# A change to a kernel

A Trainium2 kernel in Tile for eight cores. Each change is traced through the code before it is run; then its result is given, and at the end why.

## The inputs

From the reference program:

~~~python
D_MODEL = 1024
BATCH = 1
SEQ = 1024
DEPTH = 1
CHUNK = 64
N_MEM = 256
HGRN_HEADS = 4
HGRN_DK = 128
HGRN_DV = 128
HGRN_QK = HGRN_HEADS * HGRN_DK
HGRN_WIDTH = HGRN_HEADS * HGRN_DV
SB_HEADS = 8
SB_HEAD_DIM = 64
SB_WIDTH = SB_HEADS * SB_HEAD_DIM
SB_BLOCK = 128
XATTN_HEADS = 4
XATTN_HEAD_DIM = D_MODEL // XATTN_HEADS
D_FF = ((8 * D_MODEL // 3 + 255) // 256) * 256
EPS = 1e-6
IN_SIZES = (HGRN_QK, HGRN_QK, HGRN_WIDTH, HGRN_WIDTH, SB_WIDTH, SB_WIDTH, SB_WIDTH)
IN_OFFSETS = tuple(int(v) for v in np.cumsum(IN_SIZES)[:-1])
D_IN = int(sum(IN_SIZES))
kernel_name = 'hybrid_hgrn2_stickbreaking_xattn_block'
_drawn_inputs = setup_float32
def setup_float32(seed: int = 0) -> dict:
    key = jax.random.key(0)
    ks = jax.random.split(key, 20)
    def w(k, shape, fan_in):
        return jax.random.normal(k, shape, jnp.float32) * fan_in ** -0.5
    def gain(k, shape):
        return 1.0 + 0.02 * jax.random.normal(k, shape, jnp.float32)
    return dict(
        x=jax.random.normal(ks[0], (BATCH, SEQ, D_MODEL), jnp.float32),
        mem=jax.random.normal(ks[1], (BATCH, N_MEM, D_MODEL), jnp.float32),
        g_mix=gain(ks[2], (DEPTH, D_MODEL)),
        w_in=w(ks[3], (DEPTH, D_MODEL, D_IN), D_MODEL),
        lb_table=0.5 * jax.random.normal(ks[4], (DEPTH + 1, HGRN_QK), jnp.float32),
        g_hgrn=gain(ks[5], (DEPTH, HGRN_WIDTH)),
        w_gate=w(ks[6], (DEPTH, D_MODEL, 2 * D_MODEL), D_MODEL),
        w_proj_a=w(ks[7], (DEPTH, HGRN_WIDTH, D_MODEL), HGRN_WIDTH),
        w_proj_b=w(ks[8], (DEPTH, SB_WIDTH, D_MODEL), SB_WIDTH),
        w_out=w(ks[9], (DEPTH, D_MODEL, D_MODEL), D_MODEL),
        g_xattn=gain(ks[10], (DEPTH, D_MODEL)),
        g_mem=gain(ks[11], (DEPTH, D_MODEL)),
        w_xq=w(ks[12], (DEPTH, D_MODEL, D_MODEL), D_MODEL),
        w_xkv=w(ks[13], (DEPTH, D_MODEL, 2 * D_MODEL), D_MODEL),
        w_xo=w(ks[14], (DEPTH, D_MODEL, D_MODEL), D_MODEL),
        g_ffn=gain(ks[15], (DEPTH, D_MODEL)),
        w_ffn_in=w(ks[16], (DEPTH, D_MODEL, 2 * D_FF), D_MODEL),
        w_ffn_out=w(ks[17], (DEPTH, D_FF, D_MODEL), D_FF),
        g_final=gain(ks[18], (D_MODEL,)),
    )
def setup_float32(seed=0):
    import zlib
    import numpy as np
    out = dict(_drawn_inputs(seed))
    spreads = {}
    factors = {'g_mix': 4.231,
     'lb_table': 2.915,
     'g_hgrn': 8.0,
     'g_xattn': 8.0,
     'g_mem': 8.0,
     'g_ffn': 14.431,
     'g_final': 8.453}
    for name, (base, spread) in spreads.items():
        noise = np.random.default_rng([zlib.crc32(name.encode()), seed]).standard_normal(out[name].shape)
        drawn = base * np.exp(spread * noise) if base else spread * noise
        out[name] = __import__('jax').numpy.asarray(drawn.astype(out[name].dtype))
    for name, factor in factors.items():
        out[name] = (out[name] * factor).astype(out[name].dtype)
    return out
def setup_inputs():
    return {k: jnp.asarray(v).astype(jnp.bfloat16) for k, v in setup_float32(0).items()}
~~~

## The kernel

This version passes the check below. Parts that the changes do not touch are left out, as marked.

~~~python
import numpy as np
import ml_dtypes
from concourse import mybir
import concourse.bass as bass
from concourse.libnrt import PhysicalAddress, get_dma_mask_from_physical, logical_to_physical_core_id
BF = mybir.dt.bfloat16
HF = mybir.dt.float16
F32 = mybir.dt.float32
U16 = mybir.dt.uint16
AF = mybir.ActivationFunctionType
ALU = mybir.AluOpType
AX = mybir.AxisListType
RG = [list(range(8))]
EPS = 1e-6
CORES = ("core_a", "core_b", "hbm")
def input_shard_spec():
    return {"w_gate": (None, None, CORES)}
def _consts():
    i = np.arange(128)
    eye = (i[:, None] == i[None, :]).astype(np.float32)
    later = -(i[:, None] >= i[None, :]).astype(np.float32)
    neg = -np.ones((128, 128), np.float32)
    pos = np.ones((128, 128), np.float32)
    strict = (i[:, None] < i[None, :]).astype(np.float32)
    fill = np.where(strict > 0, 0.0, -60000.0)
    cb = np.concatenate([eye, later, neg, pos, strict, fill], axis=1).astype(np.float16)
    ib = eye.astype(ml_dtypes.bfloat16)
    masks = []
    for m in (64, 32, 16, 8, 4, 2, 1):
        s, t = i[:, None], i[None, :]
        masks.append((s // (2 * m) == t // (2 * m)) & (s % (2 * m) < m) & (t % (2 * m) >= m))
    masks.append(i[:, None] == i[None, :])
    cm = np.concatenate(masks, axis=1).astype(np.uint16)
    return cb, cm, ib
def kernel(tc, ins, outs):
    nc = tc.nc
    sync_dep = mybir.DependencyInfo(mybir.DependencyClass.Sync, mybir.DependencyReason.DATA)
    order_dep = mybir.DependencyInfo(mybir.DependencyClass.NoSync, mybir.DependencyReason.DATA)
    V, S, G, T = nc.vector, nc.scalar, nc.gpsimd, nc.tensor
    pid = nc.partition_id()
    half = pid // 4
    head = pid % 4
    cb_np, cm_np, ib_np = _consts()
    cb_d = nc.inline_tensor(cb_np, name="cb_table")
    cm_d = nc.inline_tensor(cm_np, name="cm_table")
    ib_d = nc.inline_tensor(ib_np, name="ib_table")
    window = []
    def load(out, in_, eng=None, depth=4):
        d = (eng or nc.sync).dma_start(out=out, in_=in_)
        if len(window) >= depth:
            tc.add_manual_dep(d.ins, window[-depth].ins.name, sync_dep, reason="prefetch window")
        window.append(d)
        return d
    def after(a, b):
        tc.add_manual_dep(a.ins, b.ins.name, order_dep, reason="order")
        return a
    with (
        tc.sbuf_pool(name="wts", bufs=1) as wp,
        tc.sbuf_pool(name="keep", bufs=1) as kp,
        tc.psum_pool(name="ps", bufs=3) as pp,
        tc.psum_pool(name="pz", bufs=5) as pq,
    ):
        rot = tc.sbuf_pool(name="rot", bufs=2)
        rp = rot.__enter__()
        def bank():
            return pp.tile([128, 512], F32, name="bank", tag="bank")
        def zbank():
            return pq.tile([128, 512], F32, name="zbank", tag="z")
        tables = []
        def table(*prev):
            t = S.preload_act_table_set("natural_log_exp_and_others")
            for p in prev:
                after(t, p)
            tables.append(t)
        def after_table(a):
            return after(a, tables[-1])
        table()
        def at(name, shape, dt, off):
            return wp.tile(shape, dt, name=name, offset=off)
        def c4(ap):
            return ap.rearrange("p (c t) -> p c t", t=128)
        x_sb = []
        xin = ins["x"][0]
        wi = ins["w_in"][0].rearrange("(k p) n -> p k n", p=128)
        def load_x(j):
            t = at("x%d" % j, [128, 1024], BF, 2048 * j)
            load(t[:], xin[j * 128:(j + 1) * 128, :], depth=8)
            x_sb.append(t)
        def load_rows(w, nm, step):
            v = ins[nm][0].rearrange("(k p) n -> p k n", p=128)
            for k in range(0, v.shape[1], step):
                load(w[:, k:k + step, :], v[:, k:k + step, :])
        cb = kp.tile([128, 768], HF, name="cb")
        ident, later, neg, _, strict, fill = (cb[:, i * 128:(i + 1) * 128] for i in range(6))
        idb = kp.tile([128, 128], BF, name="idb")
        gr = kp.tile([34, 128], BF, name="gr")
        nc.scalar.dma_start(out=idb[:], in_=ib_d[:])
        load_x(0)
        for i, nm in enumerate(("g_mix", "g_xattn", "g_mem", "g_ffn")):
            nc.scalar.dma_start(out=gr[8 * i:8 * i + 8, :], in_=ins[nm][0].rearrange("(k p) -> k p", p=128))
        nc.scalar.dma_start(out=gr[32:34, :], in_=ins["lb_table"][:, bass.ds(nc.scalar.partition_id() % 4 * 128, 128)])
        for j in range(1, 4):
            load_x(j)
        ws = at("ws", [128, 8, 192], BF, 32768)
        for i in range(3):
            load(ws[:, :, i * 64:(i + 1) * 64], wi[:, :, bass.ds(pid * 64 + (2048 + 512 * i), 64)], depth=8)
        for j in range(4, 8):
            load_x(j)
        nc.sync.dma_start(out=cb[:], in_=cb_d[:])
        wh = [at("wh%d" % i, [128, 8, 128], BF, 38912 + 2048 * i) for i in range(4)]
        mem_sb = at("mem_sb", [128, 2, 1024], BF, 63488)
        w_kv = at("w_kv", [128, 8, 2, 128], BF, 67584)
        for i, c0 in enumerate((512, 0, 1536, 1024)):
            load(wh[i][:], wi[:, :, bass.ds(head * 128 + c0, 128)])
        wg = at("wg", [128, 8, 256], BF, 55296)
        load(wg[:], ins["w_gate"][0].rearrange("(k p) n -> p k n", p=128))
        ghb = kp.tile([128, 128], BF, name="ghb")
        load(ghb[:], ins["g_hgrn"][0:1, bass.ds(head * 128, 128)].to_broadcast([128, 128]))
        cm = kp.tile([128, 1024], U16, name="cm")
        load(cm[:], cm_d[:])
        load(mem_sb[:], ins["mem"][0].rearrange("(a p) d -> p a d", p=128))
        wkv_v = ins["w_xkv"][0].rearrange("(k p) (b n) -> p k b n", p=128, b=2)
        for b in range(2):
            load(w_kv[:, :, b, :], wkv_v[:, :, b, bass.ds(pid * 128, 128)])
        x_own = kp.tile([128, 1024], BF, name="x_own", tag="t2")
        load(x_own[:], xin[bass.ds(pid * 128, 128), :])
        w_pa = at("w_pa", [128, 4, 1024], BF, 122880)
        w_pb = at("w_pb", [128, 4, 1024], BF, 131072)
        load_rows(w_pa, "w_proj_a", 1)
        load_rows(w_pb, "w_proj_b", 1)
        eps = kp.tile([128, 1], F32, name="eps")
        V.memset(eps[:], EPS)
        ones32 = kp.tile([128, 128], F32, name="ones32")
        V.memset(ones32[:], 1.0)
        pos_t = kp.tile([128, 128], HF, name="pos_t")
        V.memset(pos_t[:], 1.0)
        pos = pos_t[:]
        zo = kp.tile([128, 2], F32, name="zo")
        V.memset(zo[:, 0:1], 0.0)
        V.memset(zo[:, 1:2], 1.0)
        jm = kp.tile([128, 1], F32, name="jm")
        V.tensor_copy(jm[:], zo[:, bass.ds(half, 1)])
        ss = kp.tile([128, 10], F32, name="ss")
        rs = kp.tile([128, 10], F32, name="rs")
        V.memset(ss[:], 0.0)
        gain = kp.tile([128, 34], F32, name="gain")
        g_mix, g_xat, g_mem, g_ffn = (gain[:, 8 * i:8 * i + 8] for i in range(4))
        lbm = kp.tile([128, 1], F32, name="lbm")
        lbe = kp.tile([128, 2], F32, name="lbe")
        lbs = kp.tile([128, 1], F32, name="lbs")
        lb2 = kp.tile([128, 2], F32, name="lb2")
        nom = kp.tile([128, 1], F32, name="nom")
        gx16 = kp.tile([128, 8], F32, name="gx16")
        rs_own = kp.tile([128, 4], F32, name="rs_own")
        lb0, lb1 = lb2[:, 0:1], lb2[:, 1:2]
        def exchange(dst, src, pattern, repeat=False, stream=None):
            with tc.collective(replica_groups=RG, shared_outs=[dst], sems=1, stream=stream) as cc:
                (recv,) = cc.sems
                kw = {"repeat": pattern} if repeat else {"rearrange": pattern}
                inc = cc.remote_dma_broadcast_einops(dst, src, remote_sem=recv, **kw)
                cc.wait_inc(recv, inc, acquire=[dst])
        A2A = "R p S f -> S p R f"
        ALL = "R p f -> S p R f"
        hT = at("hT", [128, 8, 1024], BF, 16384)
        ws2 = at("ws2", [128, 8, 192], HF, 35840)
        wh2 = [at("wh2_%d" % i, [128, 8, 128], HF, 47104 + 2048 * i) for i in range(4)]
        wg2 = at("wg2", [128, 8, 256], HF, 59392)
# ... lines 168 to 170 left out
        vv = at("vv", [128, 8, 64], HF, 76288)
        def scaled(dst, src, eng, g=None):
            g = g_mix if g is None else g
            eng.tensor_tensor(dst, src, g.unsqueeze(2).to_broadcast(list(dst.shape)), op=ALU.mult)
        def turn(j):
            for g2 in range(2):
                tp = (pp if g2 else pq).tile([128, 4, 128], BF, name="tp", tag="bank" if g2 else "z")
                for k in range(4):
                    T.transpose(tp[:, k, :], x_sb[j][:, (g2 * 4 + k) * 128:(g2 * 4 + k + 1) * 128], idb[:])
                dst = hT[:, g2 * 4:g2 * 4 + 4, j * 128:(j + 1) * 128]
                if g2 == 0:
                    V.tensor_copy(dst, tp[:])
                else:
                    S.activation(dst, tp[:], AF.Copy)
        gram = [None, None]
        def squares(j):
            if j >= 4:
                sq = rp.tile([128, 1024], BF, name="sq", tag="hx")
                S.activation(sq[:], x_sb[j][:], AF.Square, accum_out=ss[:, j:j + 1])
                return
            if j % 4 == 0:
                gram[j // 4] = pp.tile([128, 4, 128], F32, name="gram", tag="bank")
            g_ = gram[j // 4][:, j % 4, :]
            t = slice(j * 128, j * 128 + 128)
            for k in range(8):
                T.matmul(g_, hT[:, k, t], hT[:, k, t], start=(k == 0), stop=(k == 7))
            gd = rp.tile([128, 128], F32, name="gd", tag="sqc")
            V.scalar_tensor_tensor(gd[:], g_, 1.0, idb[:], op0=ALU.mult, op1=ALU.mult, accum_out=ss[:, j:j + 1])
        dgs = {}
        def rs_a(h4):
            c = slice(h4 * 4, h4 * 4 + 4)
            after_table(S.activation(rs[:, c], ss[:, c], AF.Ln, scale=1.0 / 1024, bias=eps[:]))
            r_ = S.activation(rs[:, c], rs[:, c], AF.Exp, scale=-0.5)
            dgs[h4] = rp.tile([128, 4, 128], HF, name="dg", tag="ma")
            V.tensor_tensor(dgs[h4][:], idb[:].unsqueeze(1).to_broadcast([128, 4, 128]),
                            rs[:, c].unsqueeze(2).to_broadcast([128, 4, 128]), op=ALU.mult)
            return r_
        def rs_b(h4):
            rb = bank()
            T.matmul(rb[:], pos, dgs[h4][:].rearrange("p a t -> p (a t)"), start=True, stop=True)
            S.activation(rsb[:, h4 * 512:h4 * 512 + 512], rb[:], AF.Copy)
        def sb_qk(hf):
            c = slice(hf * 512, hf * 512 + 512)
            qk = zbank()
            for k in range(8):
                T.matmul(qk[:], ws2[:, k, 0:128], hT[:, k, c], start=(k == 0), stop=(k == 7))
            return qk
        def qk_out(hf, qk):
            c = slice(hf * 512, hf * 512 + 512)
            V.scalar_tensor_tensor(qT[:, c], qk[0:64, :], 0.125, rsb[0:64, c], op0=ALU.mult, op1=ALU.mult)
            V.tensor_tensor(kT[:, c], qk[64:128, :], rsb[64:128, c], op=ALU.mult)
        def sb_v(hf):
            vb = zbank()
            for j in range(4):
                for k in range(8):
                    T.matmul(vb[:, j * 64:(j + 1) * 64], hT[:, k, (hf * 4 + j) * 128:(hf * 4 + j + 1) * 128],
                             ws2[:, k, 128:192], start=(k == 0), stop=(k == 7))
            return vb
        def v_out(hf, vb):
            V.tensor_tensor(vv[:, hf * 4:hf * 4 + 4, :], vb[:, 0:256].rearrange("p (j d) -> p j d", d=64),
                            rs[:, hf * 4:hf * 4 + 4].unsqueeze(2).to_broadcast([128, 4, 64]), op=ALU.mult)
        snd_g = kp.tile([128, 8, 2, 128], HF, name="snd_g", tag="x2")
        gbs = {}
        def gates(hf, i):
            gb = gbs[hf, i] = bank()
            for k in range(8):
                T.matmul(gb[:], wg2[:, k, i * 128:(i + 1) * 128], hT[:, k, hf * 512:hf * 512 + 512],
                         start=(k == 0), stop=(k == 7))
        def gates_out(hf, i):
            S.activation(snd_g[:, hf * 4:hf * 4 + 4, i, :], c4(gbs[hf, i][:]), AF.Copy)
        EN = mybir.EngineType
        hand = tc.manual_schedule(engines={EN.PE, EN.Activation, EN.DVE})
        hand.__enter__()
        turn(0)
        turn(1)
        turn(2)
        squares(0)
        turn(3)
        squares(1)
        gp = pq.tile([128, 34], BF, name="gp", tag="z")
        T.transpose(gp[:], gr[:], idb[0:34, 0:34])
        V.tensor_copy(gain[:], gp[:])
        scaled(ws2[:, 0:4, :], ws[:, 0:4, :], G, g_mix[:, 0:4])
        squares(2)
        scaled(ws2[:, 4:8, :], ws[:, 4:8, :], V, g_mix[:, 4:8])
        squares(3)
        rs_a(0)
        qk0 = sb_qk(0)
        squares(4)
        rs_b(0)
        turn(4)
        squares(5)
        vb0 = sb_v(0)
        turn(5)
        qk_out(0, qk0)
        squares(6)
        turn(6)
        squares(7)
        v_out(0, vb0)
        turn(7)
        last_rs = rs_a(1)
        scaled(wh2[0][:], wh[0][:], G)
        qk1 = sb_qk(1)
        rs_b(1)
        vb1 = sb_v(1)
        qk_out(1, qk1)
        V.tensor_tensor(lbm[:], gain[:, 32:33], gain[:, 33:34], op=ALU.max)
        V.tensor_scalar(lbe[:], gain[:, 32:34], lbm[:], None, op0=ALU.subtract)
        lbx = after_table(S.activation(lbe[:], lbe[:], AF.Exp, accum_out=lbs[:]))
        scaled(wh2[1][:], wh[1][:], V)
        v_out(1, vb1)
        V.tensor_copy(rs_own[:], rs[:, bass.ds(half * 4, 4)])
        V.reciprocal(lbs[:], lbs[:])
        V.tensor_scalar_mul(lb2[:], lbe[:], lbs[:])
        V.tensor_scalar_mul(nom[:], lb2[:, 1:2], -1.0)
        scaled(wh2[2][:], wh[2][:], G)
        scaled(wg2[:, 0:4, :], wg[:, 0:4, :], G, g_mix[:, 0:4])
        V.tensor_scalar_mul(gx16[:], g_xat, 1.0 / 16)
        fp, qp, gq = bank(), bank(), bank()
        def h_cols(dst, i):
            for k in range(8):
                T.matmul(dst[:], wh2[i][:, k, :], hT[:, k, bass.ds(half * 512, 512)], start=(k == 0), stop=(k == 7))
        def h_rows(dst, i):
            for c in range(4):
                for k in range(8):
                    T.matmul(dst[:, c * 128:(c + 1) * 128], hT[:, k, bass.ds(half * 512 + c * 128, 128)], wh2[i][:, k, :],
                             start=(k == 0), stop=(k == 7))
        fs = at("fs", [128, 512], F32, 100864)
# ... lines 299 to 307 left out
        gs = at("gs", [128, 4, 128], HF, 114176)
        rsb_own = rsb[:, bass.ds(half * 512, 512)]
        own4 = rs_own[:].unsqueeze(2).to_broadcast([128, 4, 128])
        pieces = []
# ... lines 312 to 314 left out
        for kb in range(7, -1, -1):
            for hf in (1, 0):
                q0, q1 = max(512 * hf, 128 * kb), 512 * hf + 512
                if q0 < q1:
                    order.append((kb, hf, q0, q1))
        ofs = [77312, 86528]
        def soft(fn, *deps):
            for d_ in (last_rs, lbx):
                after(fn, d_)
            softs.append(fn)
        def piece(n):
            kb, hf, q0, q1 = order[n]
            W = q1 - q0
# ... lines 328 to 340 left out
        def running(n):
            kb, hf, q0, q1, W, diag, lbf, old = pieces[n]
            if old is None or kb == 0:
                return
            t = sums[n]
            o0 = old[1] - q0
            V.tensor_tensor(t[:, o0:W], lbf[:, o0:W], old[0][:], op=ALU.add)
            if o0:
                V.tensor_copy(t[:, 0:o0], lbf[:, 0:o0])
        sums = {}
        def piece_(n):
            piece(n)
            sums[n] = tot[order[n][1]][0] if order[n][0] > 0 else None
# ... lines 354 to 378 left out
        A = at("A", [128, 4, 128], HF, 12288)
# ... lines 380 to 389 left out
        def t_f32(name):
            return wp.tile([128, 512], F32, name=name, tag="dl", bufs=5, offset=36864)
        def t_hf(name):
            return wp.tile([128, 512], HF, name=name, tag="el", bufs=5, offset=2048)
        dvs, evs, zts, sps = {}, {}, {}, {}
        MS = (64, 32, 16, 8, 4, 2, 1, 0)
        def pairs(ap, m):
            return c4(ap).rearrange("p c (n two m) -> p c n two m", two=2, m=m)
        def diffs(li, E):
            m = MS[li]
            dvs[li] = t_f32("dv")
            b5 = b[:].rearrange("p (n two m) -> p n two m", two=2, m=m)
            d5 = dvs[li][:].rearrange("p (n two m) -> p n two m", two=2, m=m)
            ref = b5[:, :, 0, m - 1:m].to_broadcast([128, 256 // m, m])
            E.tensor_tensor(d5[:, :, 0, :], ref, b5[:, :, 0, :], op=ALU.subtract)
            E.tensor_tensor(d5[:, :, 1, :], b5[:, :, 1, :], ref, op=ALU.subtract)
        def decays(li):
            evs[li] = t_hf("ev")
            after_table(S.activation(evs[li][:], dvs[li][:], AF.Exp))
        def operands(li):
            m = MS[li]
            zts[li] = wp.tile([128, 512], HF, name="zt", tag="zt", bufs=2, offset=13312)
            for i0, o in ((0, kh), (1, qh)):
                V.tensor_tensor(pairs(zts[li][:], m)[:, :, :, i0, :], pairs(evs[li][:], m)[:, :, :, i0, :],
                                o[:].rearrange("p c (n two m) -> p c n two m", two=2, m=m)[:, :, :, i0, :], op=ALU.mult)
        def level(li):
            sps[li] = bank()
            for c in range(4):
                cc_ = slice(c * 128, (c + 1) * 128)
                l_, r_ = (zts[li][:, cc_], zts[li][:, cc_]) if MS[li] else (kh[:, c, :], qh[:, c, :])
                T.matmul(sps[li][:, cc_], l_, r_, start=True, stop=True)
        def keep_level(li):
            mk = cm[:, li * 128:(li + 1) * 128].unsqueeze(1).to_broadcast([128, 4, 128])
            V.copy_predicated(A[:], mk, c4(sps[li][:]))
# ... lines 424 to 427 left out
        def logits(n):
            kb, hf, q0, q1, W, diag, lbf, old = pieces[n]
            pz = pzs[n] = zbank()
            T.matmul(pz[:, 0:W], kT[:, kb * 128:(kb + 1) * 128], qT[:, q0:q1], start=True, stop=False)
            if old is not None:
                T.matmul(pz[:, old[1] - q0:W], neg, old[0][:], start=False, stop=False, skip_group_check=True)
            if diag:
                T.matmul(pz[:, 0:128], ident, fill, start=False, stop=False, skip_group_check=True)
            T.matmul(pz[:, 0:W], later, lbf[:], start=False, stop=True)
        def weights(n):
            W = pieces[n][4]
            aws[n] = wp.tile([128, 512], HF, name="aw", tag="aw", bufs=2, offset=119136)
            exps.append(after_table(S.activation(aws[n][:, 0:W], pzs[n][:, 0:W], AF.Exp)))
        def values(n):
            kb, hf, q0, q1, W, diag, lbf, old = pieces[n]
            T.matmul(oacc[hf][0:64, q0 - 512 * hf:q1 - 512 * hf], vv[:, kb, :], aws[n][:, 0:W],
                     start=first[hf], stop=(kb == 0), skip_group_check=True)
            first[hf] = False
# ... lines 446 to 480 left out
        tk2 = pp.tile([128, 4, 128], HF, name="tk2", tag="bank")
# ... lines 482 to 540 left out
        keep_level(5)
        V.tensor_scalar_mul(stb[0][:], rcv_st[:, bass.ds(head, 1), :].rearrange("p a t -> p (a t)"), jm[:])
        for c in range(1, 4):
            V.scalar_tensor_tensor(stb[c][:], stb[0][:], pre[:, c - 1:c], st[c - 1][:], op0=ALU.mult, op1=ALU.add)
# ... lines 545 to 548 left out
        keep_level(7)
        ob = bank()
        for c in range(4):
            T.matmul(ob[:, c * 128:(c + 1) * 128], qb[:, c, :], stb[c][:], start=(c == 0), stop=False,
                     skip_group_check=True)
        for c in range(4):
            T.matmul(ob[:, c * 128:(c + 1) * 128], A[:, c, :], vh[:, c, :], start=False, stop=(c == 3),
                     skip_group_check=True)
        gates_out(1, 0)
        oss = kp.tile([128, 4], F32, name="oss")
        ors = kp.tile([128, 4], F32, name="ors")
        for c in range(4):
            osq = rp.tile([128, 128], BF, name="osq", tag="osq")
            S.activation(osq[:], ob[:, c * 128:(c + 1) * 128], AF.Square, accum_out=oss[:, c:c + 1])
        after_table(S.activation(ors[:], oss[:], AF.Ln, scale=1.0 / 128, bias=eps[:]))
        last_ors = S.activation(ors[:], ors[:], AF.Exp, scale=-0.5)
        logits(8)
        values(7)
# ... lines 567 to 574 left out
        ty = pp.tile([128, 4, 128], HF, name="ty", tag="bank")
        for c in range(4):
            T.transpose(ty[:, c, :], ya[:, c, :], ident)
        gates(1, 1)
        snd_ya = at("snd_ya", [128, 8, 128], HF, 107008)
        V.tensor_copy(snd_ya[:].rearrange("p (j c) t -> p j (c t)", j=2),
                      ty[:].rearrange("p c t -> p (c t)").unsqueeze(1).to_broadcast([128, 2, 512]))
        rcv_ya = at("rcv_ya", [128, 8, 128], HF, 102912)
        exchange(rcv_ya[:], snd_ya[:], A2A, stream="ya")
        logits(10)
        values(9)
        gates_out(1, 1)
        weights(10)
        gate = kp.tile([128, 16, 128], HF, name="gate")
        exchange(gate[:].rearrange("p (r i) t -> p r (i t)", i=2), snd_g[:].rearrange("p s i t -> p s (i t)"),
                 A2A, stream="gate")
        rs_row = kp.tile([128, 128], HF, name="rs_row")
        V.tensor_copy(rs_row[:], rsb[:, bass.ds(pid * 128, 128)])
        mT = at("mT", [128, 8, 256], BF, 51200)
        w_kv2 = at("w_kv2", [128, 8, 256], HF, 55296)
        scaled(w_kv2[:], w_kv[:].rearrange("p k b n -> p k (b n)"), G, g_mem)
        mgr = bank()
        for a in range(2):
            for g2 in range(2):
                tm = (pp if g2 else pq).tile([128, 4, 128], BF, name="tm", tag="bank" if g2 else "z")
                for k in range(4):
                    T.transpose(tm[:, k, :], mem_sb[:, a, (g2 * 4 + k) * 128:(g2 * 4 + k + 1) * 128], idb[:])
                V.tensor_copy(mT[:, g2 * 4:g2 * 4 + 4, a * 128:(a + 1) * 128], tm[:])
        logits(11)
        values(10)
        for a in range(2):
            t = slice(a * 128, a * 128 + 128)
            for k in range(8):
                T.matmul(mgr[:, t], mT[:, k, t], mT[:, k, t], start=(k == 0), stop=(k == 7))
        for a in range(2):
            gd = rp.tile([128, 128], F32, name="gd", tag="sqc")
            V.scalar_tensor_tensor(gd[:], mgr[:, a * 128:a * 128 + 128], 1.0, idb[:], op0=ALU.mult, op1=ALU.mult,
                                   accum_out=ss[:, 8 + a:9 + a])
        weights(11)
        exps.append(after_table(S.activation(rs[:, 8:10], ss[:, 8:10], AF.Ln, scale=1.0 / 1024, bias=eps[:])))
        exps.append(after_table(S.activation(rs[:, 8:10], rs[:, 8:10], AF.Exp, scale=-0.5)))
        sig_table = S.preload_act_table_set("sigmoid_and_others")
        for e in exps:
            after(sig_table, e)
        values(11)
        snd_yb = at("snd_yb", [64, 8, 128], HF, 93696)
        V.tensor_copy(snd_yb[:, 4:8, :], c4(oacc[1][0:64, :]))
        S.activation(snd_yb[:, 0:4, :], c4(oacc[0][0:64, :]), AF.Copy)
        rcv_yb = kp.tile([64, 8, 128], HF, name="rcv_yb", tag="t4")
        exchange(rcv_yb[:], snd_yb[:], A2A, stream="yb")
        w_o = at("w_o", [128, 8, 1024], BF, 139264)
        w_q = at("w_q", [128, 8, 1024], BF, 32768)
        w_xo = at("w_xo", [128, 8, 1024], BF, 16384)
        load_rows(w_o, "w_out", 1)
        load_rows(w_q, "w_xq", 1)
        w_qv = w_q[:].bitcast(HF)
        for k in range(8):
            G.tensor_scalar_mul(w_qv[:, k, :], w_q[:, k, :], gx16[:, k:k + 1])
        load_rows(w_xo, "w_xo", 1)
        fv = ins["w_ffn_in"][0].rearrange("(k p) (b n) -> p k b n", p=128, b=2)
        fo = ins["w_ffn_out"][0].rearrange("(k p) n -> p k n", p=128)
        ffn = []
        def load_ffn(u, o_in, o_out):
            n = min(4, 22 - 4 * u)
            wi_ = at("f_in%d" % u, [128, 8, 2, n * 128], BF, o_in)
            wo_ = at("f_out%d" % u, [128, n, 1024], BF, o_out)
            for b_ in range(2):
                for k in range(0, 8, 2):
                    load(wi_[:, k:k + 2, b_, :], fv[:, k:k + 2, b_, u * 512:u * 512 + n * 128])
            for i in range(n):
                load(wo_[:, i, :], fo[:, 4 * u + i, :])
            ffn.append((n, wi_, wo_))
        kv = at("kv", [128, 8, 512], HF, 8192)
        dgm = rp.tile([128, 2, 128], HF, name="dgm", tag="ma")
        V.tensor_tensor(dgm[:], idb[:].unsqueeze(1).to_broadcast([128, 2, 128]),
                        rs[:, 8:10].unsqueeze(2).to_broadcast([128, 2, 128]), op=ALU.mult)
        rbm = zbank()
        T.matmul(rbm[:, 0:256], pos, dgm[:].rearrange("p a t -> p (a t)"), start=True, stop=True)
        rsm = rp.tile([128, 256], F32, name="rsm", tag="sqc")
        S.activation(rsm[:], rbm[:, 0:256], AF.Copy)
        kvp = bank()
        for k in range(8):
            T.matmul(kvp[:, 0:256], w_kv2[:, k, 0:128], mT[:, k, :], start=(k == 0), stop=(k == 7))
        for a in range(2):
            for k in range(8):
                T.matmul(kvp[:, 256 + a * 128:384 + a * 128], mT[:, k, a * 128:(a + 1) * 128], w_kv2[:, k, 128:256],
                         start=(k == 0), stop=(k == 7))
        snd_kv = kp.tile([128, 512], HF, name="snd_kv")
        V.tensor_tensor(snd_kv[:, 0:256], kvp[:, 0:256], rsm[:], op=ALU.mult)
        V.tensor_tensor(c4(snd_kv[:, 256:512]), c4(kvp[:, 256:512]), rs[:, 8:10].unsqueeze(2).to_broadcast([128, 2, 128]),
                        op=ALU.mult)
        exchange(kv[:], snd_kv[:], ALL, repeat=True, stream="kv")
        tx = pp.tile([128, 8, 128], BF, name="tx", tag="bank")
        for k in range(8):
            T.transpose(tx[:, k, :], x_own[:, k * 128:(k + 1) * 128], idb[:])
        xT = kp.tile([128, 8, 128], BF, name="xT")
        S.activation(xT[:], tx[:], AF.Copy)
        def gate_in(a):
            gv = gate[:, a * 8:a * 8 + 8, :]
            V.tensor_tensor(gv, gv, rs_row[:].unsqueeze(1).to_broadcast([128, 8, 128]), op=ALU.mult)
        def gate_on(a):
            gv = gate[:, a * 8:a * 8 + 8, :]
            sg = S.activation(gv, gv, AF.Sigmoid)
            after(sg, sig_table)
            return sg
        yaT = kp.tile([128, 4, 128], HF, name="yaT")
        V.tensor_copy(yaT[:], rcv_ya[:, bass.ds(half * 4, 4), :])
        gate_in(0)
        sg0 = gate_on(0)
# ... lines 684 to 686 left out
        ybT = kp.tile([128, 4, 128], HF, name="ybT")
# ... lines 688 to 690 left out
        def proj(w, kn, rhs, between=None):
            bk = [bank(), zbank()]
            kh_ = kn // 2
            for h2_ in range(2):
                for n in range(8):
                    for k in range(h2_ * kh_, h2_ * kh_ + kh_):
                        T.matmul(bk[n // 4][:, (n % 4) * 128:(n % 4 + 1) * 128], w[:, k, n * 128:(n + 1) * 128],
                                 rhs[:, k, :], start=(k == 0 and n % 4 == 0), stop=(k == kn - 1),
                                 skip_group_check=True)
                    if h2_ == 1 and n % 4 == 3:
                        yield n // 4, slice(n // 4 * 4, n // 4 * 4 + 4), c4(bk[n // 4][:])
                if h2_ == 0 and between:
                    between()
        mT2 = rp.tile([128, 8, 128], HF, name="mT2", tag="mT2", bufs=1)
        mb = rp.tile([128, 8, 128], HF, name="mb", tag="mb", bufs=1)
        for g2, sl, p in proj(w_pa, 4, yaT):
            V.tensor_tensor(mb[:, sl, :], p, gate[:, sl, :], op=ALU.mult)
        for g2, sl, p in proj(w_pb, 4, ybT):
            ma = rp.tile([128, 4, 128], HF, name="ma", tag="ma")
            V.tensor_tensor(ma[:], p, gate[:, 8 + g2 * 4:12 + g2 * 4, :], op=ALU.mult)
            V.tensor_tensor(mT2[:, sl, :], ma[:], mb[:, sl, :], op=ALU.add)
        load_ffn(0, 72192, 88576)
        load_ffn(1, 96768, 113152)
        class Norm:
            def __init__(self, column=False):
                self.ssp = zbank()
                self.n = 1 if column else 128
                self.rs = rp.tile([128, self.n], F32, name="rsc", tag="rsc%d" % self.n)
                self.sq = []
            def square(self, xs):
                sq = rp.tile([128, 4, 128], BF, name="sqc", tag="sqc")
                S.activation(sq[:], xs, AF.Square)
                self.sq.append(sq)
            def total(self):
                for i in range(8):
                    sq = self.sq[i // 4][:, i % 4, :]
                    l_, r_ = (sq, pos[:, 0:1]) if self.n == 1 else (pos, sq)
                    T.matmul(self.ssp[:, 0:self.n], l_, r_, start=(i == 0), stop=(i == 7))
                after_table(S.activation(self.rs[:], self.ssp[:, 0:self.n], AF.Ln, scale=1.0 / 1024, bias=eps[:]))
                after_table(S.activation(self.rs[:], self.rs[:], AF.Exp, scale=-0.5))
            def all(self, n):
                return self.rs[:].unsqueeze(1).to_broadcast([128, n, 128])
        def residual(src, old, oldg, g, x_, xg_, nrm):
            for g2, sl, p in src:
                for i in range(4):
                    n = g2 * 4 + i
                    V.scalar_tensor_tensor(xg_[:, n, :], p[:, i, :], g[:, n:n + 1], oldg[:, n, :], op0=ALU.mult, op1=ALU.add)
                V.tensor_tensor(x_[:, sl, :], p, old[:, sl, :], op=ALU.add)
                nrm.square(x_[:, sl, :])
        x1 = at("x1", [128, 8, 128], F32, 0)
        x1h = kp.tile([128, 8, 128], HF, name="x1h", tag="t2")
        n2 = Norm(True)
        x1p = []
        for g2, sl, p in proj(w_o, 8, mT2):
            V.tensor_tensor(x1h[:, sl, :], p, xT[:, sl, :], op=ALU.add)
            n2.square(x1h[:, sl, :])
            x1p.append((sl, p))
        for sl, p in x1p:
            V.tensor_tensor(x1[:, sl, :], p, xT[:, sl, :], op=ALU.add)
        x1f = kp.tile([128, 8, 128], F32, name="x1f", tag="xg")
        G.tensor_tensor(x1f[:], x1[:], g_ffn.unsqueeze(2).to_broadcast([128, 8, 128]), op=ALU.mult)
        qx = at("qx", [128, 8, 128], HF, 4096)
        pr = rp.tile([128, 4, 256], HF, name="pr", tag="mT2", bufs=1)
        mx = kp.tile([128, 4], F32, name="mx")
        sm = kp.tile([128, 4], F32, name="sm")
        pT = kp.tile([128, 4, 2, 128], HF, name="pT", tag="t4")
        oT = at("oT", [128, 8, 128], HF, 6144)
        qbk = [zbank(), zbank()]
        scs, obk, tpps = [bank(), bank()], {}, {}
        def part(bk, w, rhs, g2, kh_):
            for n in range(4):
                for k in range(kh_ * 4, kh_ * 4 + 4):
                    T.matmul(bk[g2][:, n * 128:(n + 1) * 128], w[:, k, (g2 * 4 + n) * 128:(g2 * 4 + n + 1) * 128],
                             rhs[:, k, :], start=(k == 0 and n == 0), stop=(k == 7), skip_group_check=True)
        def q_out(g2):
            m_ = slice(g2 * 4, g2 * 4 + 2)
            V.tensor_copy(qx[:, m_, :], c4(qbk[g2][:])[:, 0:2, :])
            m_ = slice(g2 * 4 + 2, g2 * 4 + 4)
            S.copy(qx[:, m_, :], c4(qbk[g2][:])[:, 2:4, :])
        def score(hd):
            sc = scs[hd // 2][:, hd % 2 * 256:hd % 2 * 256 + 256]
            for kk in range(2):
                T.matmul(sc, qx[:, 2 * hd + kk, :], kv[:, 2 * hd + kk, 0:256], start=(kk == 0), stop=(kk == 1))
        def soften(hd):
            sc = scs[hd // 2][:, hd % 2 * 256:hd % 2 * 256 + 256]
            h1 = slice(hd, hd + 1)
            V.tensor_reduce(mx[:, h1], sc, axis=AX.X, op=ALU.max, negate=True)
            V.tensor_scalar_mul(mx[:, h1], mx[:, h1], n2.rs[:])
            after_table(S.activation(pr[:, hd, :], sc, AF.Exp, bias=mx[:, h1], scale=n2.rs[:], accum_out=sm[:, h1]))
        def divide(hd):
            h1 = slice(hd, hd + 1)
            V.reciprocal(sm[:, h1], sm[:, h1])
            V.tensor_scalar_mul(pr[:, hd, :], pr[:, hd, :], sm[:, h1])
        def turn_back(g2):
            tpp = pq.tile([128, 4, 128], HF, name="tpp", tag="z")
            for i in range(2):
                for nb in range(2):
                    T.transpose(tpp[:, i * 2 + nb, :], pr[:, g2 * 2 + i, nb * 128:(nb + 1) * 128], ident)
            S.activation(pT[:, g2 * 2:g2 * 2 + 2, :, :].rearrange("p a b t -> p (a b) t"), tpp[:], AF.Copy)
        def heads_out(g2):
            op4 = bank()
            for i in range(4):
                mm = g2 * 4 + i
                for nb in range(2):
                    T.matmul(op4[:, i * 128:(i + 1) * 128], kv[:, mm, 256 + nb * 128:384 + nb * 128], pT[:, mm // 2, nb, :],
                             start=(nb == 0), stop=(nb == 1))
            m_ = slice(g2 * 4, g2 * 4 + 2)
            V.tensor_copy(oT[:, m_, :], c4(op4[:])[:, 0:2, :])
            m_ = slice(g2 * 4 + 2, g2 * 4 + 4)
            S.copy(oT[:, m_, :], c4(op4[:])[:, 2:4, :])
        part(qbk, w_qv, x1h, 0, 0)
        part(qbk, w_qv, x1h, 0, 1)
        n2.total()
        q_out(0)
        part(qbk, w_qv, x1h, 1, 0)
        score(0)
        score(1)
        part(qbk, w_qv, x1h, 1, 1)
        soften(0)
        q_out(1)
        soften(1)
        divide(0)
        divide(1)
        turn_back(0)
        score(2)
        score(3)
        soften(2)
        soften(3)
        heads_out(0)
        divide(2)
        divide(3)
        load_ffn(2, 139264, 122880)
        xbk = [zbank(), zbank()]
        part(xbk, w_xo, oT, 0, 0)
        turn_back(1)
        part(xbk, w_xo, oT, 1, 0)
        heads_out(1)
        def xo_out():
            for g2 in range(2):
                part(xbk, w_xo, oT, g2, 1)
                yield g2, slice(g2 * 4, g2 * 4 + 4), c4(xbk[g2][:])
        load_ffn(3, 32768, 131072)
        x2 = kp.tile([128, 8, 128], F32, name="x2", tag="x2")
        x2g = kp.tile([128, 8, 128], BF, name="x2g")
        x2b = kp.tile([128, 8, 128], HF, name="x2b", tag="t4")
# ... lines 836 to 839 left out
        gfb = kp.tile([128, 1024], BF, name="gfb")
        load(gfb[:], ins["g_final"][:].unsqueeze(0).to_broadcast([128, 1024]))
        hand.__exit__(None, None, None)
        n3.total()
        h3 = kp.tile([128, 8, 128], HF, name="h3", tag="t2")
        for g2 in range(2):
            sl = slice(g2 * 4, g2 * 4 + 4)
            G.tensor_copy(x2b[:, sl, :], x2[:, sl, :])
            hx = rp.tile([128, 4, 128], F32, name="hx", tag="hx")
# ... lines 849 to 851 left out
        for k in range(8):
            T.matmul(yacc[k // 4][:, k % 4 * 128:(k % 4 + 1) * 128], x2b[:, k, :], ident, start=(k % 4 == 0), stop=False,
                     skip_group_check=True)
        for u, (n, wi_, wo_) in enumerate(ffn):
            rhs = x2g if u == 0 else h3
            w_ = n * 128
            gb, ub = bank(), zbank()
            for kk, bsel in ((0, 0), (0, 1), (1, 0), (1, 1)) if u == 0 else ((0, 0), (1, 0), (0, 1), (1, 1)):
                for dst in ((gb, ub)[bsel],):
# ... lines 861 to 864 left out
            sl_ = rp.tile([128, 512], HF, name="silu", tag="silu")
            hid = rp.tile([128, 512], BF, name="hid", tag="hid", bufs=3)
            if u == 0:
                gsc = rp.tile([128, 512], F32, name="gsc", tag="hx")
                usc = rp.tile([128, 512], F32, name="usc", tag="hx")
# ... lines 870 to 882 left out
        every = [wp.tile([128, 7, 512], BF, name="every%d" % c, offset=72192 + 7168 * c) for c in range(2)]
        for e in every:
            G.memset(e[:], 0.0)
        fss = kp.tile([128, 2], F32, name="fss")
        frs = kp.tile([128, 1], F32, name="frs")
        for c in range(2):
            fsq = rp.tile([128, 512], BF, name="fsq", tag="sqc")
# ... lines 890 to 895 left out
        for c in range(2):
            yo = kp.tile([128, 512], BF, name="yo%d" % c, tag="yo%d" % c)
# ... lines 898 to 920 left out
~~~

## The check

Each version is built for the chip and then run in the instruction-level simulator with its race detector on. The run must end, and the outputs must be finite and agree with the reference within bounds. A version can fail by a data race, a semaphore race, a deadlock, NaN or inf, wrong values, a read of memory that it has not written, or a refusal by the build. The simulator fills memory that was never written with NaN and refuses most reads of bytes that still belong to an earlier tile. Tile gives a tile its slot at its first write; tiles of one tag take their slots in the order in which the code first writes them, while other ready work may be reordered; a deadlock over slots is found when the kernel is built.

## Change 1, to the kernel above

~~~diff
--- before.py
+++ after.py
@@ -1,5 +1,4 @@
 import numpy as np
-import ml_dtypes
 from concourse import mybir
 import concourse.bass as bass
 from concourse.libnrt import PhysicalAddress, get_dma_mask_from_physical, logical_to_physical_core_id
@@ -24,26 +23,21 @@
     strict = (i[:, None] < i[None, :]).astype(np.float32)
     fill = np.where(strict > 0, 0.0, -60000.0)
     cb = np.concatenate([eye, later, neg, pos, strict, fill], axis=1).astype(np.float16)
-    ib = eye.astype(ml_dtypes.bfloat16)
     masks = []
     for m in (64, 32, 16, 8, 4, 2, 1):
         s, t = i[:, None], i[None, :]
         masks.append((s // (2 * m) == t // (2 * m)) & (s % (2 * m) < m) & (t % (2 * m) >= m))
     masks.append(i[:, None] == i[None, :])
     cm = np.concatenate(masks, axis=1).astype(np.uint16)
-    return cb, cm, ib
+    return cb, cm
 def kernel(tc, ins, outs):
     nc = tc.nc
     sync_dep = mybir.DependencyInfo(mybir.DependencyClass.Sync, mybir.DependencyReason.DATA)
     order_dep = mybir.DependencyInfo(mybir.DependencyClass.NoSync, mybir.DependencyReason.DATA)
     V, S, G, T = nc.vector, nc.scalar, nc.gpsimd, nc.tensor
-    pid = nc.partition_id()
-    half = pid // 4
-    head = pid % 4
-    cb_np, cm_np, ib_np = _consts()
+    cb_np, cm_np = _consts()
     cb_d = nc.inline_tensor(cb_np, name="cb_table")
     cm_d = nc.inline_tensor(cm_np, name="cm_table")
-    ib_d = nc.inline_tensor(ib_np, name="ib_table")
     window = []
     def load(out, in_, eng=None, depth=4):
         d = (eng or nc.sync).dma_start(out=out, in_=in_)
@@ -93,14 +87,19 @@
         cb = kp.tile([128, 768], HF, name="cb")
         ident, later, neg, _, strict, fill = (cb[:, i * 128:(i + 1) * 128] for i in range(6))
         idb = kp.tile([128, 128], BF, name="idb")
-        gr = kp.tile([34, 128], BF, name="gr")
-        nc.scalar.dma_start(out=idb[:], in_=ib_d[:])
-        load_x(0)
+        gr = kp.tile([32, 128], BF, name="gr")
+        lr = kp.tile([2, 128], BF, name="lr")
+        oneb = kp.tile([128, 128], BF, name="oneb")
+        V.memset(oneb[:], 1.0)
+        G.affine_select(idb[:], oneb[:], [[-1, 128]], ALU.is_equal, 0.0, base=0, channel_multiplier=1)
+        for j in range(4):
+            load_x(j)
         for i, nm in enumerate(("g_mix", "g_xattn", "g_mem", "g_ffn")):
             nc.scalar.dma_start(out=gr[8 * i:8 * i + 8, :], in_=ins[nm][0].rearrange("(k p) -> k p", p=128))
-        nc.scalar.dma_start(out=gr[32:34, :], in_=ins["lb_table"][:, bass.ds(nc.scalar.partition_id() % 4 * 128, 128)])
-        for j in range(1, 4):
-            load_x(j)
+        nc.scalar.dma_start(out=lr[:], in_=ins["lb_table"][:, bass.ds(nc.scalar.partition_id() % 4 * 128, 128)])
+        pid = nc.partition_id()
+        half = pid // 4
+        head = pid % 4
         ws = at("ws", [128, 8, 192], BF, 32768)
         for i in range(3):
             load(ws[:, :, i * 64:(i + 1) * 64], wi[:, :, bass.ds(pid * 64 + (2048 + 512 * i), 64)], depth=8)
@@ -178,7 +177,7 @@
                 for k in range(4):
                     T.transpose(tp[:, k, :], x_sb[j][:, (g2 * 4 + k) * 128:(g2 * 4 + k + 1) * 128], idb[:])
                 dst = hT[:, g2 * 4:g2 * 4 + 4, j * 128:(j + 1) * 128]
-                if g2 == 0:
+                if g2 == 0 or j in (5, 7):
                     V.tensor_copy(dst, tp[:])
                 else:
                     S.activation(dst, tp[:], AF.Copy)
@@ -248,31 +247,34 @@
         turn(3)
         squares(1)
         gp = pq.tile([128, 34], BF, name="gp", tag="z")
-        T.transpose(gp[:], gr[:], idb[0:34, 0:34])
-        V.tensor_copy(gain[:], gp[:])
+        T.transpose(gp[:, 0:32], gr[:], idb[0:32, 0:32])
+        V.tensor_copy(gain[:, 0:32], gp[:, 0:32])
         scaled(ws2[:, 0:4, :], ws[:, 0:4, :], G, g_mix[:, 0:4])
+        scaled(ws2[:, 4:8, :], ws[:, 4:8, :], V, g_mix[:, 4:8])
         squares(2)
-        scaled(ws2[:, 4:8, :], ws[:, 4:8, :], V, g_mix[:, 4:8])
         squares(3)
+        squares(4)
         rs_a(0)
+        turn(4)
         qk0 = sb_qk(0)
-        squares(4)
+        turn(5)
+        squares(5)
         rs_b(0)
-        turn(4)
-        squares(5)
+        turn(6)
+        squares(6)
         vb0 = sb_v(0)
-        turn(5)
+        turn(7)
         qk_out(0, qk0)
-        squares(6)
-        turn(6)
         squares(7)
         v_out(0, vb0)
-        turn(7)
         last_rs = rs_a(1)
         scaled(wh2[0][:], wh[0][:], G)
         qk1 = sb_qk(1)
+        gp2 = pq.tile([128, 2], BF, name="gp2", tag="z")
+        T.transpose(gp2[:], lr[:], idb[0:2, 0:2])
         rs_b(1)
         vb1 = sb_v(1)
+        V.tensor_copy(gain[:, 32:34], gp2[:])
         qk_out(1, qk1)
         V.tensor_tensor(lbm[:], gain[:, 32:33], gain[:, 33:34], op=ALU.max)
         V.tensor_scalar(lbe[:], gain[:, 32:34], lbm[:], None, op0=ALU.subtract)
@@ -581,6 +583,13 @@
                       ty[:].rearrange("p c t -> p (c t)").unsqueeze(1).to_broadcast([128, 2, 512]))
         rcv_ya = at("rcv_ya", [128, 8, 128], HF, 102912)
         exchange(rcv_ya[:], snd_ya[:], A2A, stream="ya")
+        w_o = at("w_o", [128, 8, 1024], BF, 139264)
+        w_q = at("w_q", [128, 8, 1024], BF, 32768)
+        load_rows(w_o, "w_out", 1)
+        load_rows(w_q, "w_xq", 1)
+        w_qv = w_q[:].bitcast(HF)
+        for k in range(8):
+            V.tensor_scalar_mul(w_qv[:, k, :], w_q[:, k, :], gx16[:, k:k + 1])
         logits(10)
         values(9)
         gates_out(1, 1)
@@ -622,14 +631,7 @@
         S.activation(snd_yb[:, 0:4, :], c4(oacc[0][0:64, :]), AF.Copy)
         rcv_yb = kp.tile([64, 8, 128], HF, name="rcv_yb", tag="t4")
         exchange(rcv_yb[:], snd_yb[:], A2A, stream="yb")
-        w_o = at("w_o", [128, 8, 1024], BF, 139264)
-        w_q = at("w_q", [128, 8, 1024], BF, 32768)
         w_xo = at("w_xo", [128, 8, 1024], BF, 16384)
-        load_rows(w_o, "w_out", 1)
-        load_rows(w_q, "w_xq", 1)
-        w_qv = w_q[:].bitcast(HF)
-        for k in range(8):
-            G.tensor_scalar_mul(w_qv[:, k, :], w_q[:, k, :], gx16[:, k:k + 1])
         load_rows(w_xo, "w_xo", 1)
         fv = ins["w_ffn_in"][0].rearrange("(k p) (b n) -> p k b n", p=128, b=2)
         fo = ins["w_ffn_out"][0].rearrange("(k p) n -> p k n", p=128)
@@ -664,11 +666,6 @@
         V.tensor_tensor(c4(snd_kv[:, 256:512]), c4(kvp[:, 256:512]), rs[:, 8:10].unsqueeze(2).to_broadcast([128, 2, 128]),
                         op=ALU.mult)
         exchange(kv[:], snd_kv[:], ALL, repeat=True, stream="kv")
-        tx = pp.tile([128, 8, 128], BF, name="tx", tag="bank")
-        for k in range(8):
-            T.transpose(tx[:, k, :], x_own[:, k * 128:(k + 1) * 128], idb[:])
-        xT = kp.tile([128, 8, 128], BF, name="xT")
-        S.activation(xT[:], tx[:], AF.Copy)
         def gate_in(a):
             gv = gate[:, a * 8:a * 8 + 8, :]
             V.tensor_tensor(gv, gv, rs_row[:].unsqueeze(1).to_broadcast([128, 8, 128]), op=ALU.mult)
@@ -709,6 +706,11 @@
             ma = rp.tile([128, 4, 128], HF, name="ma", tag="ma")
             V.tensor_tensor(ma[:], p, gate[:, 8 + g2 * 4:12 + g2 * 4, :], op=ALU.mult)
             V.tensor_tensor(mT2[:, sl, :], ma[:], mb[:, sl, :], op=ALU.add)
+        tx = pp.tile([128, 8, 128], BF, name="tx", tag="bank")
+        for k in range(8):
+            T.transpose(tx[:, k, :], x_own[:, k * 128:(k + 1) * 128], idb[:])
+        xT = kp.tile([128, 8, 128], BF, name="xT")
+        S.activation(xT[:], tx[:], AF.Copy)
         load_ffn(0, 72192, 88576)
         load_ffn(1, 96768, 113152)
         class Norm:
@@ -771,12 +773,6 @@
             sc = scs[hd // 2][:, hd % 2 * 256:hd % 2 * 256 + 256]
             for kk in range(2):
                 T.matmul(sc, qx[:, 2 * hd + kk, :], kv[:, 2 * hd + kk, 0:256], start=(kk == 0), stop=(kk == 1))
-        def soften(hd):
-            sc = scs[hd // 2][:, hd % 2 * 256:hd % 2 * 256 + 256]
-            h1 = slice(hd, hd + 1)
-            V.tensor_reduce(mx[:, h1], sc, axis=AX.X, op=ALU.max, negate=True)
-            V.tensor_scalar_mul(mx[:, h1], mx[:, h1], n2.rs[:])
-            after_table(S.activation(pr[:, hd, :], sc, AF.Exp, bias=mx[:, h1], scale=n2.rs[:], accum_out=sm[:, h1]))
         def divide(hd):
             h1 = slice(hd, hd + 1)
             V.reciprocal(sm[:, h1], sm[:, h1])
@@ -806,16 +802,29 @@
         score(0)
         score(1)
         part(qbk, w_qv, x1h, 1, 1)
-        soften(0)
+        score(2)
+        score(3)
+        def peak(hd):
+            h1 = slice(hd, hd + 1)
+            V.tensor_reduce(mx[:, h1], scs[hd // 2][:, hd % 2 * 256:hd % 2 * 256 + 256], axis=AX.X, op=ALU.max,
+                            negate=True)
+            V.tensor_scalar_mul(mx[:, h1], mx[:, h1], n2.rs[:])
+        def spread(hd):
+            h1 = slice(hd, hd + 1)
+            after_table(S.activation(pr[:, hd, :], scs[hd // 2][:, hd % 2 * 256:hd % 2 * 256 + 256], AF.Exp, bias=mx[:, h1],
+                                     scale=n2.rs[:], accum_out=sm[:, h1]))
+        peak(0)
+        peak(1)
+        spread(0)
         q_out(1)
-        soften(1)
+        spread(1)
         divide(0)
         divide(1)
+        peak(2)
         turn_back(0)
-        score(2)
-        score(3)
-        soften(2)
-        soften(3)
+        peak(3)
+        spread(2)
+        spread(3)
         heads_out(0)
         divide(2)
         divide(3)
~~~

### Trace

1. The diff, hunk by hunk.
 - `ml_dtypes`, `ib` and `ib_d` go; `_consts` returns two arrays.
 - `pid`, `half`, `head` are computed after the scalar-queue loads.
 - `gr` becomes [32,128]; `lr` [2,128] and `oneb` are new; `idb` is built by `G.affine_select`.
 - `turn` copies on V for both halves when j is 5 or 7.
 - The hand order of `turn`, `squares`, `scaled` changes; `gp2` (tag z) carries the lb rows into `gain[:, 32:34]`.
 - `w_o` (139264) and `w_q` (32768) load after the ya exchange; the `gx16` scaling moves from G to V.
 - `tx`/`xT` move after the `w_pb` projection.
 - `soften` splits into `peak` and `spread`; `score(2)`, `score(3)` move up.

2. Identity. The pattern `[[-1, 128]]` with `channel_multiplier=1`, `base=0` gives p - f; `is_equal` keeps 1.0 where p = f and puts 0.0 elsewhere. That is eye(128), as `ib` was. `oneb` is written by `V.memset` before, both tiles are bf16 SBUF, and GpSimd touches no PSUM here. `turn(0)` reads `idb` after it in code order, so Tile has a writer to wait on.

3. Is any of `pid`, `half`, `head` used before its new place? `load_x` uses constants, and the `lb_table` load calls `nc.scalar.partition_id()` itself. The first use is `bass.ds(pid * 64 + ...)` for `ws`, after the definition. Closed.

4. Gains. `gr` has four writes of 8 rows, 0 to 31, all read by `T.transpose(gp[:, 0:32], gr[:], idb[0:32, 0:32])`: in [32,128], out [128,32]. `lr` [2,128] gives `gp2` [128,2] with `idb[0:2, 0:2]`. `V.tensor_copy(gain[:, 32:34], gp2[:])` precedes `V.tensor_tensor(lbm[:], gain[:, 32:33], ...)` on V and in the code. The columns of `gp` left unwritten, 32 and 33, are no longer copied. Clean.

5. Hand order, first trips. Does `squares(4)` before `turn(4)` read something missing? For j >= 4 it reads `x_sb[4]`, not `hT`, and writes `ss[:, 4:5]`; x4 is loaded earlier. `squares(0..3)` each follow the matching `turn`. `rs_a(0)` reads `ss[:, 0:4]` after `squares(3)`. `rs_a(1)` reads `ss[:, 4:8]` after `squares(7)`. `sb_qk(1)` needs `hT` columns 512 to 1023, from `turn(4)` to `turn(7)`, all before it.

6. Slots there. Tag z has 5: `turn(4)` part, `qk0`, `turn(5)` part, `turn(6)` part, `vb0`, `turn(7)` part. The copy that frees `turn(4)`'s slot stands in the code before `qk0` is drained, and `qk_out(0)` comes after `turn(7)`; with qk0 and vb0 held, three slots remain for the turns. Tag bank has 3: `gram` ends at `squares(3)`, then single-use `tp` and `rb`. At the end `qk1`, `gp2`, `vb1` take three z slots. No cycle.

7. `w_q` at 32768 spans 16384 bytes, to 49152. Its range covers `ws2` (35840 to 38912), the `dl` slots (36864 to 47104), `wh` and `wh2[0]` (47104 to 49152). The printed users (`sb_qk`, `sb_v`, `diffs`, `decays`) precede the ya exchange; calls of `h_cols`/`h_rows` and some level calls are in lines left out (partly left out: piece), but `keep_level(7)`, the last level, is before `ob`. `mT` begins at 51200. The later tiles `w_kv2` (55296) and `snd_yb` (93696) are clear. Nothing printed reads the old data later.

8. The V scaling: `V.tensor_scalar_mul(w_qv[:, k, :], w_q[:, k, :], gx16[:, k:k + 1])` is in place at the same addresses with equal 2-byte widths; `gx16` is set much earlier. V stalls for the load, which waits only on earlier loads and earlier readers. No cycle is visible.

9. `tx`. `x_own` has kp tag t2, shared with `x1h`. `T.transpose(tx[:, k, :], x_own...)` is still before the first write of `x1h` in the `w_o` loop, and `xT` is written before that loop reads it. `tx` takes the bank slot after the two projection banks, each drained by V. Closed.

10. The attention reorder. `q_out(0)` writes `m_ = slice(0, 2)` and `slice(2, 4)`: `qx[:, 0:4, :]`. `q_out(1)` writes `slice(4, 6)` and `slice(6, 8)`: `qx[:, 4:8, :]`. `score(hd)` reads `qx[:, 2 * hd + kk, :]`: hd 0 reads 0,1; hd 1 reads 2,3; hd 2 reads 4,5; hd 3 reads 6,7.

11. New order: `q_out(0)`, `part(qbk, w_qv, x1h, 1, 0)`, `score(0)`, `score(1)`, `part(qbk, w_qv, x1h, 1, 1)`, `score(2)`, `score(3)`, `peak(0)`, `peak(1)`, `spread(0)`, `q_out(1)`. Does any other line write `qx[:, 4:8, :]` before `score(2)`? `qx` is made by `at("qx", ..., 4096)` and its only printed writers are the two `q_out` calls. None does. In the old order `q_out(1)` came before `score(2)`.

12. Could the scheduler mend it? Code order fixes the dependence: `score(2)` precedes the writer, so it gives `q_out(1)` a write-after-read edge, the reverse of what is needed. PE is also inside `hand`. `q_out(1)` follows the read on every schedule.

13. Which bytes? `qx` columns 4 to 7 are bytes 4096 + 4·256 = 5120 up to 6144. The `el` tag (offset 2048, 1024-byte slots) has its slot 3 at exactly 5120, and x2 lay at 4096 to 6144 earlier. So the matmul reads bytes that `qx` never wrote, last filled by earlier tiles. The simulator refuses such a read.

14. `peak`/`spread` otherwise: `mx`, `sm`, `n2.rs` are written before use, and `scs[1]` is a bank of its own, so no collision with `scs[0]`'s readers arises.

15. Weighing. Every earlier hunk closes on printed lines. The read in `score(2)` of `qx[:, 4:6, :]` before `q_out(1)` happens on every schedule. If the refusal did not come, stale scores would give wrong values or NaN, but the read itself comes first. The forecast is a failure by a read of memory not written under that tile.

Verdict before the run: it reads memory that it has not written, or goes out of bounds (chance of passing: 3 in 100).

### Result

The version read memory that it had not written, or went out of bounds.

~~~text
concourse.bass_interp.WorkerFailure: Worker process crashed during simulation: 2 (exit code 1), 6 (exit code 1), 8 (exit code 1)
Worker 2 raised RuntimeError: Attempt to read data for sbuf tensor qx_1360 (id: 194) accessed memory that's potentially conflicting with
- ev_870 (line 395, id: 142)
(The other workers' errors are in this exception's `raised`, and on stderr.)
~~~

## Trying a fix

Steps 10 to 13 found this: `qx_1360` is read by `score(2)` and `score(3)` before `q_out(1)` writes its upper half, where bytes still belong to `ev_870`, an `el` slot. Both scores must follow `q_out(1)` and precede `peak(2)`; placing them directly after `q_out(1)` keeps the split.

~~~diff
--- before.py
+++ after.py
@@ -803,6 +803,4 @@
         score(1)
         part(qbk, w_qv, x1h, 1, 1)
-        score(2)
-        score(3)
         def peak(hd):
             h1 = slice(hd, hd + 1)
@@ -818,4 +816,6 @@
         spread(0)
         q_out(1)
+        score(2)
+        score(3)
         spread(1)
         divide(0)
~~~

All of `qx[:, 4:8, :]` is then written before `score(2)` reads it, and `peak(2)` still follows both scores. `q_out(1)` needs only `qbk[1]` and instructions ahead of it on V and S, so PE's wait closes no cycle. The first writes of tag `bank` stay `scs[0]`, `scs[1]`, `op4`. Everything before `qx` ran; the later part of the change, such as the moved `xT`, could still hide a fault, but none is printed. Chance of passing: 90 in 100.

The patched version passed the check.

The patched version passed, so the refused read is cured in the simulator; it was not run on a chip. The moved and added hunks passed together, none tested alone. The patch gives up scoring heads 2 and 3 on PE before `q_out(1)`, but keeps both scores ahead of `turn_back(0)`; directly after `spread(1)` would also do. The try's "precede `peak(2)`" is too strict for `score(3)`: the first reader of its result is `peak(3)`. The moved `xT` is not in the later part of the change: it stands before `qx` in the code, and `x1h`, from which `qx` is computed, already needs it.

## Why change 1 failed

Tile takes dependences from the code's order: outside loops and critical sections, a write that stands after a read of the same bytes waits for that read and cannot supply it. In the kernel before the change, `q_out(1)` stood between `soften(0)` and `soften(1)`, and `score(2)` and `score(3)` came only after `turn_back(0)`, so the write of their columns stood before both reads. The message does not name the reading instruction; `score(2)`, the first to touch those columns, is the likely one.

A chip would be harmed too, by the code: the matmuls would multiply leftover data for heads 2 and 3, giving wrong scores (not run).

The trace in hindsight. Steps 10 to 13 decided it, and they hold. Step 6 holds too: with `qk0` and `vb0` held, three of the five z slots remain for the turns. Step 7 rested on left-out lines for `h_cols`, `h_rows` and some level calls, so step 15's "Every earlier hunk closes on printed lines" claims too much. Step 7 also counts `diffs` and `decays` among the printed users, though only their definitions are printed, and leaves `ws` (32768 to 35840) out of the tiles that `w_q` covers. The patched version keeps every other hunk, so it settles the doubts over the identity, the z slots and `w_q` at 32768 for the simulator.

To carry over. When instructions are hoisted past other calls, list which slice each reads and check that the call writing that slice still stands earlier in the code.
